# A change to a kernel

A Trainium2 kernel in Tile. Each change is traced through the code before it is run; then its result is given, and at the end why.

## The inputs

From the reference program:

~~~python
D_MODEL = 2048
BATCH = 1
SEQ = 1024
DEPTH = 1
N_MIXERS = 3
EXPAND = 2
D_INNER = EXPAND * D_MODEL
CHUNK = 128
A_GROUPS = 8
A_GROUP_DIM = D_INNER // A_GROUPS
B_GROUPS = 8
B_GROUP_DIM = D_INNER // B_GROUPS
POOL_WINDOWS = (2, 4, 8, 16)
C_GROUPS = len(POOL_WINDOWS)
C_GROUP_DIM = D_INNER // C_GROUPS
EPS = 1e-6
kernel_name = "hybrid_gmlp_fnet_pool_encoder"
_drawn_inputs = setup_inputs
def setup_inputs(seed: int = 0) -> dict:
    key = jax.random.key(seed)
    ks = jax.random.split(key, 20)
    na, nb, nc = _layers_of_kind(0), _layers_of_kind(1), _layers_of_kind(2)
    f32 = jnp.float32
    nrm = lambda k, shape, s: jax.random.normal(k, shape, f32) * s
    din = D_MODEL ** -0.5
    dout = D_INNER ** -0.5
    return {
        "x": jax.random.normal(ks[0], (BATCH, SEQ, D_MODEL), f32),
        "a_norm": 1.0 + nrm(ks[1], (na, D_MODEL), 0.05),
        "a_w_in": nrm(ks[2], (na, D_MODEL, 3 * D_INNER), din),
        "a_v_gain": 1.0 + nrm(ks[3], (na, D_INNER), 0.05),
        "a_w_s": nrm(ks[4], (na, A_GROUPS, CHUNK, CHUNK), 0.5 * CHUNK ** -0.5),
        "a_b_s": 1.0 + nrm(ks[5], (na, A_GROUPS, CHUNK), 0.1),
        "a_w_out": nrm(ks[6], (na, D_INNER, D_MODEL), dout),
        "b_norm": 1.0 + nrm(ks[7], (nb, D_MODEL), 0.05),
        "b_w_in": nrm(ks[8], (nb, D_MODEL, 2 * D_INNER), din),
        "b_w_mix": nrm(ks[9], (nb, B_GROUPS, B_GROUP_DIM, B_GROUP_DIM), B_GROUP_DIM ** -0.5),
        "b_w_out": nrm(ks[10], (nb, D_INNER, D_MODEL), dout),
        "c_norm": 1.0 + nrm(ks[11], (nc, D_MODEL), 0.05),
        "c_w_in": nrm(ks[12], (nc, D_MODEL, 2 * D_INNER), din),
        "c_w_mix": nrm(ks[13], (nc, C_GROUPS, C_GROUP_DIM, C_GROUP_DIM), C_GROUP_DIM ** -0.5),
        "c_scale": 1.0 + nrm(ks[14], (nc, D_INNER), 0.1),
        "c_w_out": nrm(ks[15], (nc, D_INNER, D_MODEL), dout),
        "final_norm": 1.0 + nrm(ks[16], (D_MODEL,), 0.05),
    }
def setup_inputs(seed=0):
    import zlib
    import numpy as np
    out = dict(_drawn_inputs(seed))
    spreads = {}
    factors = {'a_v_gain': 6.355}
    for name, (base, spread) in spreads.items():
        noise = np.random.default_rng([zlib.crc32(name.encode()), seed]).standard_normal(out[name].shape)
        drawn = base * np.exp(spread * noise) if base else spread * noise
        out[name] = __import__('jax').numpy.asarray(drawn.astype(out[name].dtype))
    for name, factor in factors.items():
        out[name] = (out[name] * factor).astype(out[name].dtype)
    return out
~~~

## The kernel

This version passes the check below.

~~~python
from contextlib import ExitStack
import concourse.bass as bass
import concourse.tile as tile
from concourse import mybir
from concourse._compat import with_exitstack
F32 = mybir.dt.float32
F32R = mybir.dt.float32r
AF = mybir.ActivationFunctionType
ALU = mybir.AluOpType
PSUM = bass.MemoryType.PSUM
DRAM = bass.MemoryType.DRAM
P = 128
EPS = 1e-6
A_OF = {1: (11, 1, 22), 2: (21, 1, 22), 3: (11,), 4: (22,), 5: (11, 1, 12), 6: (21, -1, 11), 7: (12, -1, 22)}
B_OF = {1: (11, 1, 22), 2: (11,), 3: (12, -1, 22), 4: (21, -1, 11), 5: (22,), 6: (11, 1, 12), 7: (21, 1, 22)}
IN_ORDER = (1, 2, 5, 4, 3, 7, 6)
FIRST_ORDER = (5, 3, 6, 1, 2, 4, 7)
OUT_ORDER = (3, 5, 2, 4, 1, 7, 6)
TO_C = {1: ((11, 1), (22, 1)), 2: ((21, 1), (22, -1)), 3: ((12, 1), (22, 1)), 4: ((11, 1), (21, 1)),
        5: ((12, 1), (11, -1)), 6: ((22, 1),), 7: ((11, 1),)}
DONE_AFTER = {3: (), 5: (12,), 2: (), 4: (21,), 1: (), 7: (11,), 6: (22,)}
@with_exitstack
def gmlp_kernel(ctx, tc, x, xT, g_in, w_in, gain, wsT, bsT, w_out, fnorm, out):
    nc = tc.nc
    S, D = x.shape
    E = w_out.shape[0]
    NCH = S // P
    HCH = NCH // 2
    HT = S // 2
    G = wsT.shape[0]
    C = E // G
    CB = C // P
    JI = D // P // 4
    JO = E // P // 4
    NV = G // 2
    Q = 32
    AHEAD, LOADS = 2, 3
    main = ctx.enter_context(tc.tile_pool(name="main", bufs=1))
    ps = ctx.enter_context(tc.tile_pool(name="ps", bufs=1, space=PSUM))
    dram = ctx.enter_context(tc.tile_pool(name="dram", bufs=1, space=DRAM))
    SLOTS = {"big": 25, "hl": 6, "sum": 3, "ax": 16}
    def slot(tag, name, dt=F32):
        return main.tile([P, 2, C], dt, tag=tag, name=name, bufs=SLOTS[tag])
    def bank_set(n, name):
        return [ps.tile([P, 2, 512], F32, tag=f"set{n}_{t}", name=f"{name}_{t}") for t in range(2)]
    def const(shape, name):
        return main.tile(shape, F32, tag=name, name=name)
    g_sb = const([P, D // P], "g_sb")
    nc.gpsimd.dma_start(out=g_sb, in_=g_in)
    bs_sb = const([P, G], "bs_sb")
    nc.gpsimd.dma_start(out=bs_sb, in_=bsT)
    mhalf = const([P, NCH], "mhalf")
    nc.gpsimd.memset(mhalf, -0.5)
    ws_sb = const([P, G, P], "ws_sb")
    rv = const([P, NCH], "rv")
    ssv = const([P, NCH, G], "ssv")
    ssv_t = const([P, NCH], "ssv_t")
    ss_t = const([P, NCH], "ss_t")
    rx = [const([P, HCH], f"rx{h}") for h in range(2)]
    m_all = const([P, NCH], "m_all")
    def inv_rms(ss, width, r):
        m = m_all if ss.shape[1] > 1 else main.tile([P, 1], F32, tag="m_inv", name="m_inv", bufs=2)
        nc.vector.tensor_scalar(out=m, in0=ss, scalar1=1.0 / width, scalar2=EPS, op0=ALU.mult, op1=ALU.add)
        nc.gpsimd.tensor_tensor(out=r, in0=m, in1=mhalf[:, : ss.shape[1]], op=ALU.pow)
    def split(raw, hi, lo):
        nc.scalar.activation(out=hi, in_=raw, func=AF.Copy)
        nc.vector.tensor_tensor(out=lo, in0=raw, in1=hi.bitcast(F32), op=ALU.subtract)
    def split_y(raw, hi, lo):
        rv_, hv = [t.rearrange("p u (q m t) -> p (u q) m t", m=HCH, t=Q) if t is raw else
                   t.rearrange("p a b -> p (a b)").rearrange("p (m n t) -> p n m t", m=HCH, t=Q) for t in (raw, hi)]
        nc.scalar.activation(out=hv, in_=rv_, func=AF.Copy)
        rm, hm, lm = rv_.rearrange("p n m t -> p m n t"), hv.rearrange("p n m t -> p m n t"), None
        lm = lo.rearrange("p a b -> p (a b)").rearrange("p (m n t) -> p m n t", m=HCH, t=Q)
        nc.vector.tensor_tensor(out=lm, in0=rm, in1=hm.bitcast(F32), op=ALU.subtract)
    def mm3(acc, ah, al, bh, bl, start, stop, on=False):
        nc.tensor.matmul(out=acc, lhsT=ah, rhs=bh, start=start, stop=False, skip_group_check=on)
        nc.tensor.matmul(out=acc, lhsT=ah, rhs=bl, start=False, stop=False, skip_group_check=on)
        nc.tensor.matmul(out=acc, lhsT=al, rhs=bh, start=False, stop=stop, skip_group_check=on)
    def combine(of, load, tag, name):
        if len(of) == 1:
            return load(of[0])
        a, b = load(of[0]), load(of[2])
        s = slot("sum", name)
        nc.vector.tensor_tensor(out=s, in0=a, in1=b, op=ALU.add if of[1] > 0 else ALU.subtract)
        return s
    strips = [((E + 2 * i * C), (E + (2 * i + 1) * C)) for i in range(NV)]
    strips += [(g * C, 2 * E + g * C) for g in range(G)]
    outs = [(0, C), (2 * C, 3 * C)]
    steps = [("in", s, p, j) for s in range(len(strips)) for p in (IN_ORDER if s else FIRST_ORDER) for j in range(JI)]
    n_in = len(steps)
    steps += [("out", s, p, j) for p in OUT_ORDER for s in range(len(outs)) for j in range(JO)]
    v_dram = [[dram.tile([P, HCH, C], F32, tag=f"v{g}_{h}", name=f"v{g}_{h}") for h in range(2)] for g in range(G)]
    y_dram = [[dram.tile([C, HT], F32, tag=f"y{g}_{h}", name=f"y{g}_{h}") for h in range(2)] for g in range(G)]
    a_dram = {(p, j): [dram.tile([P, 2, HT], F32, tag=f"a{p}_{j}{l}", name=f"a{p}_{j}{l}") for l in "hl"]
              for p in IN_ORDER for j in range(JI)}
    wraw, yraw, wparts, aparts = {}, {}, {}, {}
    hx = {}
    def load_w(step, block, us=None):
        kind, s, p, j = step
        mat, cols, n = (w_in, strips, JI) if kind == "in" else (w_out, outs, JO)
        key = (kind, s, 0 if kind == "in" else p, block, j)
        if key not in wraw or us is not None:
            k = ((block // 10 - 1) * n + j) * 2 * P
            col = cols[s][block % 10 - 1]
            if key not in wraw:
                wraw[key] = slot("big", "w_raw")
            order = "(u p) c -> p u c" if kind == "in" else "(p u) c -> p u c"
            src = mat[k:k + 2 * P, col:col + C].rearrange(order, p=P)
            us = slice(0, 2) if us is None else us
            nc.sync.dma_start(out=wraw[key][:, us], in_=src[:, us])
        return wraw[key]
    def load_y(step, block):
        _, _, p, j = step
        key = (p, block, j)
        if key not in yraw:
            g, b = divmod(((block % 10 - 1) * JO + j) * 2, CB)
            if g == G - 1 and halves_of_y[0] < 2 * G:
                work_all()
            yraw[key] = slot("big", "y_raw")
            nc.gpsimd.dma_start(
                out=yraw[key], in_=y_dram[g][block // 10 - 1][b * P:(b + 2) * P].rearrange("(p u) t -> p u t", p=P))
        return yraw[key]
    def prefetch(i):
        if i >= len(steps):
            return
        kind, s, p, j = step = steps[i]
        for block in B_OF[p][::2]:
            load_w(step, block)
        if kind == "in" and s > 0:
            parts = [slot("big", f"a_{l}", F32R) for l in ("hi", "lo")]
            for t, d in zip(parts, a_dram[p, j]):
                nc.sync.dma_start(out=t.bitcast(F32), in_=d)
            aparts[i] = parts
        if kind == "out" and s == 0:
            for block in A_OF[p][::2]:
                load_y(step, block)
    def feed_x(i):
        step = steps[i]
        of, j = A_OF[step[2]], step[3]
        key = lambda block: ((block % 10 - 1) * JI + j, block // 10 - 1)
        hi, lo = aparts[i] = [slot("ax", f"a_{l}", F32R) for l in ("hi", "lo")]
        g_of = lambda block, u: g_sb[:, key(block)[0] * 2 + u:key(block)[0] * 2 + u + 1]
        raw = hx[key(of[0])]
        if len(of) > 1 and of[0] % 10 != of[2] % 10:
            raw2, hs = hx[key(of[2])], slot("sum", "a_sum")
            for u in range(2):
                nc.scalar.activation(out=hs[:, u], in_=raw2[:, u], func=AF.Copy, scale=g_of(of[2], u))
                nc.vector.scalar_tensor_tensor(
                    out=hs[:, u], in0=raw[:, u], scalar=g_of(of[0], u), in1=hs[:, u], op0=ALU.mult, op1=ALU.add)
                if i == 0:
                    split(hs[:, u], hi[:, u], lo[:, u])
            if i:
                split(hs, hi, lo)
        else:
            if len(of) > 1:
                hs = slot("sum", "a_sum")
                nc.vector.tensor_tensor(
                    out=hs, in0=raw, in1=hx[key(of[2])], op=ALU.add if of[1] > 0 else ALU.subtract)
                raw = hs
            for u in range(2):
                nc.scalar.activation(out=hi[:, u], in_=raw[:, u], func=AF.Copy, scale=g_of(of[0], u))
                nc.vector.scalar_tensor_tensor(
                    out=lo[:, u], in0=raw[:, u], scalar=g_of(of[0], u), in1=hi[:, u].bitcast(F32),
                    op0=ALU.mult, op1=ALU.subtract)
        owed.append(zip((hi, lo), a_dram[step[2], j]))
        while len(owed) > (2 if i < n_first - 1 else 0):
            for t, d in owed.pop(0):
                nc.gpsimd.dma_start(out=d, in_=t.bitcast(F32))
    owed = []
    n_first = len(IN_ORDER) * JI
    def feed(i):
        if i >= len(steps):
            return
        kind, s, p, j = step = steps[i]
        if kind == "in" and s == 0:
            feed_x(i)
        elif kind == "out" and s == 0:
            raw = combine(A_OF[p], lambda b: load_y(step, b), "sum", "a_sum")
            tag = "big" if (p == OUT_ORDER[0] and j >= JO - 4) or (p == OUT_ORDER[-1] and j == JO - 1) else "ax"
            parts = [slot(tag, f"a_{l}", F32R) for l in ("hi", "lo")]
            split_y(raw, *parts)
            aparts[i] = parts
        elif kind == "out":
            aparts[i] = aparts[i - JO]
        raw = combine(B_OF[p], lambda b: load_w(step, b), "sum", "w_sum")
        wparts[i] = [slot("hl", f"w_{l}", F32R) for l in ("hi", "lo")]
        for us in (slice(0, 1), slice(1, 2)) if i == 0 else (slice(0, 2),):
            split(raw[:, us], *[t[:, us] for t in wparts[i]])
    soon, later = [], []
    def work(us=2.3):
        while soon or (later and us > 0):
            cost, what = (soon or later).pop(0)
            us -= cost
            what()
    def work_all():
        while soon or later:
            work(1e9)
    ones = slot("ax", "ones")
    nc.vector.memset(ones, 1.0)
    eye = ones[:, 1, :P]
    nc.gpsimd.affine_select(
        out=eye, in_=ones[:, 0, :P], pattern=[[-1, P]], compare_op=ALU.is_equal, fill=0.0, base=0, channel_multiplier=1)
    order_x = [jj for j in range(JI) for jj in (j, JI + j)]
    sums = {}
    def load_x(jj, h, us=None):
        if (jj, h) not in hx:
            hx[jj, h] = slot("big", "x_t")
        src = xT[jj * 2 * P:(jj + 1) * 2 * P, h * HT:(h + 1) * HT].rearrange("(u p) c -> p u c", p=P)
        us = slice(0, 2) if us is None else us
        nc.sync.dma_start(out=hx[jj, h][:, us], in_=src[:, us])
    def square_x(jj, h):
        sq = slot("ax", "sq_x")
        nc.scalar.activation(out=sq, in_=hx[jj, h], func=AF.Square)
        if h in sums:
            nc.vector.tensor_tensor(out=sums[h], in0=sums[h], in1=sq, op=ALU.add)
        else:
            sums[h] = sq
    def scale_x(h):
        sq = sums[h]
        nc.vector.tensor_tensor(out=sq[:, 0], in0=sq[:, 0], in1=sq[:, 1], op=ALU.add)
        ss_x = bank_set(0, f"ss_x{h}")[0]
        nc.tensor.matmul(out=ss_x[:, 0], lhsT=ones[:, 0, :P], rhs=sq[:, 0], start=True, stop=True)
        dv = sq[:, 1].rearrange("p (b c) -> p b c", c=P)
        nc.vector.tensor_tensor(
            out=dv, in0=ss_x[:, 0].rearrange("p (b c) -> p b c", c=P),
            in1=eye.rearrange("p (a c) -> p a c", a=1).broadcast_to([P, HCH, P]), op=ALU.mult)
        cs = slice(h * HCH, (h + 1) * HCH)
        nc.vector.tensor_reduce(out=ss_t[:, cs], in_=dv, axis=mybir.AxisListType.X, op=ALU.add)
        nc.vector.tensor_scalar(
            out=m_all[:, cs], in0=ss_t[:, cs], scalar1=1.0 / D, scalar2=EPS, op0=ALU.mult, op1=ALU.add)
        nc.gpsimd.tensor_tensor(out=rx[h], in0=m_all[:, cs], in1=mhalf[:, cs], op=ALU.pow)
    def first_step(i):
        if 2 <= i < 10:
            load_x(i - 2, 1)
        if i == 4:
            nc.gpsimd.dma_start(out=ws_sb, in_=wsT.rearrange("g q p -> q g p"))
        if 1 <= i < 17:
            h, n = divmod(i - 1, 8)
            square_x(order_x[n] if h == 0 else n, h)
        if i in (9, 17):
            scale_x(i // 10)
        if i in (10, 20):
            for t in range(2):
                later.append((0, lambda t=t, act=waiting[i // 10]: act(t)))
    waiting = {}
    nc.scalar.activation(out=m_all, in_=mhalf, func=AF.Copy)
    for us in (slice(0, 1), slice(1, 2)):
        load_x(0, 0, us)
        load_x(JI, 0, us)
        load_w(steps[0], B_OF[steps[0][2]][0], us)
    for j in range(1, JI):
        load_x(j, 0)
        load_x(JI + j, 0)
        if j < LOADS:
            prefetch(j)
    def finish_v(g, half, t, c, v, gains):
        if c == 0:
            sqs[0] = slot("ax", "sq_v")
        n = half * HCH + 2 * t + c
        nc.scalar.activation(out=sqs[0][:, c], in_=v[:, c], func=AF.Square, accum_out=ssv[:, n, g:g + 1])
        nc.vector.tensor_tensor(out=v[:, c], in0=v[:, c], in1=gains[:, g % 2], op=ALU.mult)
        if c == 1:
            nc.gpsimd.dma_start(out=v_dram[g][half][:, 2 * t:2 * t + 2], in_=v)
    sqs = {}
    def finish_rv():
        nc.vector.tensor_reduce(out=ssv_t, in_=ssv, axis=mybir.AxisListType.X, op=ALU.add)
        inv_rms(ssv_t, E, rv)
    spatial = {}
    def load_v(g, c):
        h, t = divmod(c, 2)
        spatial["v", c] = slot("ax", "v_raw")
        nc.gpsimd.dma_start(out=spatial["v", c], in_=v_dram[g][h][:, 2 * t:2 * t + 2])
    def prepare_spatial(g, c):
        vr = spatial.pop(("v", c))
        vp = [slot("ax", f"v_{l}", F32R) for l in ("hi", "lo")]
        split(vr, *vp)
        if c % 2 == 0:
            spatial["w"] = slot("ax", "ws_hl", F32R).rearrange("p a (l b) -> p a l b", l=4)
        ws = spatial["w"]
        for u in range(2):
            n = 2 * c + u
            at = 2 * (c % 2) + u
            wh, wl = ws[:, 0, at], ws[:, 1, at]
            nc.scalar.activation(out=wh, in_=ws_sb[:, g], func=AF.Copy, scale=rv[:, n:n + 1])
            nc.vector.scalar_tensor_tensor(
                out=wl, in0=ws_sb[:, g], scalar=rv[:, n:n + 1], in1=wh.bitcast(F32),
                op0=ALU.mult, op1=ALU.subtract)
            spatial[n] = wh, wl, vp[0][:, u], vp[1][:, u]
    def apply_spatial(g, half, n_set, prod):
        banks = bank_set(n_set, f"sv{g}_{half}")
        for m in range(HCH):
            sv = banks[m // 2][:, m % 2]
            wh, wl, vh, vl = spatial[half * HCH + m]
            mm3(sv, wh, wl, vh, vl, True, True)
        for m in range(HCH):
            sv = banks[m // 2][:, m % 2]
            y = prod[m // 2][:, m % 2]
            nc.vector.scalar_tensor_tensor(
                out=y, in0=sv, scalar=bs_sb[:, g:g + 1], in1=y, op0=ALU.add, op1=ALU.mult)
        for m in range(HCH):
            later.append((0.8, lambda m=m: finish_y(g, half, m, prod[m // 2][:, m % 2])))
    def spatial_step(k, g, cs, n_set):
        for c, at in enumerate((0, 1, 4, 6)):
            if k == at:
                load_v(g, c)
        for c, at in enumerate((2, 3, 6, 8)):
            if k == at:
                prepare_spatial(g, c)
        if k in (6, 10):
            work(0)
            half = k // 10
            apply_spatial(g, half, n_set[half], cs[11 + 10 * half])
    yts = {}
    def finish_y(g, half, m, y):
        if m == 0:
            yts[0] = [slot("ax", f"y_t{n}").rearrange("p a (b c) -> p (a b) c", c=P) for n in range(2)]
        yv = y.rearrange("t (n b c) -> t n b c", n=2, c=Q)
        for n in range(2):
            nc.vector.transpose(out=yts[0][n][:, :, m * Q:(m + 1) * Q], in_=yv[:, n])
        if m == HCH - 1:
            yd = y_dram[g][half].rearrange("(n b c) t -> n c b t", n=2, c=Q)
            for n in range(2):
                for q in range(P // Q):
                    nc.gpsimd.dma_start(out=yd[n, :, :, q * P:(q + 1) * P], in_=yts[0][n][q * Q:(q + 1) * Q])
            halves_of_y[0] += 1
    halves_of_y = [0]
    def products(i, banks, fresh, ms=range(4)):
        _, _, p, j = steps[i]
        (ah, al), (bh, bl) = aparts[i], wparts[i]
        last = j == (JI if i < n_in else JO) - 1
        at = [t.rearrange("p a (m c) -> p a m c", c=P) if i < n_in else
              t.rearrange("p a b -> p (a b)").rearrange("p (m a c) -> p a m c", a=2, c=P) for t in (ah, al)]
        for u in range(2):
            for m in ms:
                mm3(banks[m // 2][:, m % 2], at[0][:, u, m], at[1][:, u, m], bh[:, u], bl[:, u],
                    fresh and j == 0 and u == 0, last and u == 1, not fresh)
    def advance(i):
        prefetch(i + LOADS)
        feed(i + AHEAD)
    for i in range(AHEAD):
        feed(i)
    i = 0
    before = None
    for s in range(len(strips)):
        is_v = s < NV
        g = s - NV
        a = (s - 1) % 2
        b = 1 - a
        sets, cs, gains = {}, {}, None
        mixing = g, cs, (b, a)
        if is_v:
            gains = slot("ax", "gain_b")
            load_gains = lambda s=s, gains=gains: nc.gpsimd.dma_start(
                out=gains.rearrange("p a b -> p (a b)"),
                in_=gain[:, 2 * s * C:2 * (s + 1) * C].broadcast_to([P, 2 * C]))
        def act(block, t, src, s=s, g=g, is_v=is_v, cs=cs, gains=gains):
            half, n = block // 10 - 1, block % 10 - 1
            d = cs[block][t]
            for c in range(2):
                at = 2 * t + c
                nc.scalar.activation(
                    out=d[:, c], in_=src[:, c], func=AF.Gelu_apprx_tanh if is_v or n == 0 else AF.Silu,
                    scale=rx[half][:, at:at + 1])
            if is_v:
                for c in range(2):
                    later.append((0.7, lambda c=c: finish_v(2 * s + n, half, t, c, d, gains)))
            elif block in (11, 22):
                u = cs[10 * (half + 1) + 1][t]
                gt = cs[10 * (half + 1) + 2][t]
                soon.append((1.2, lambda: nc.vector.tensor_tensor(out=u, in0=u, in1=gt, op=ALU.mult)))
        def end_of(p, banks, s=s, cs=cs, act=act):
            for t in range(2):
                if s == 0 and p in (5, 1):
                    if t == 0 and p == 5:
                        cs["u"] = [slot("ax", f"u{t}") for t in range(2)]
                    if p == 5:
                        soon.append((0, lambda t=t: nc.scalar.activation(
                            out=cs["u"][t], in_=banks[t], func=AF.Copy, scale=-1.0)))
                    else:
                        soon.append((1.2, lambda t=t: nc.vector.tensor_tensor(
                            out=cs["u"][t], in0=cs["u"][t], in1=banks[t], op=ALU.add)))
                elif p == 1:
                    if t == 0:
                        cs["u"] = [slot("ax", f"u{t}") for t in range(2)]
                    soon.append((0, lambda t=t: nc.scalar.activation(out=cs["u"][t], in_=banks[t], func=AF.Copy)))
                elif p in (2, 5):
                    soon.append((1.2, lambda t=t: nc.vector.tensor_tensor(
                        out=cs["u"][t], in0=cs["u"][t], in1=banks[t], op=ALU.subtract)))
                    if s == 0:
                        soon.append((1.2, lambda t=t: nc.vector.tensor_tensor(
                            out=cs[22][t], in0=cs[22][t], in1=cs["u"][t], op=ALU.add)))
                        waiting[2] = lambda t: act(22, t, cs[22][t])
                elif s == 0 and p == 6:
                    if t == 0:
                        cs[22] = [slot("ax", f"c22_{t}") for t in range(2)]
                    soon.append((0, lambda t=t: nc.scalar.activation(out=cs[22][t], in_=banks[t], func=AF.Copy)))
                elif p in (4, 3):
                    block = 21 if p == 4 else 12
                    if t == 0:
                        cs[block] = [slot("ax", f"c{block}_{t}") for t in range(2)]
                    if s == 0 and p == 3:
                        soon.append((0, lambda t=t: nc.scalar.activation(out=cs[12][t], in_=banks[t], func=AF.Copy)))
                        waiting[1] = lambda t: act(12, t, cs[12][t])
                    else:
                        soon.append((0, lambda t=t, block=block: act(block, t, banks[t])))
                else:
                    block = 11 if p == 7 else 22
                    if t == 0:
                        us = cs["u"]
                        new = s > 0 and p == 7
                        cs[block] = [slot("ax", f"c{block}_{t}") for t in range(2)] if new else us
                    def last(t=t, block=block):
                        nc.vector.tensor_tensor(out=cs[block][t], in0=us[t], in1=banks[t], op=ALU.add)
                        act(block, t, cs[block][t])
                    soon.append((1.2, last))
        for p in IN_ORDER if s else FIRST_ORDER:
            fresh = p in (1, 2, 5)
            if s == 0:
                work(0)
            if fresh:
                sets[p] = bank_set(b if p == (2 if s else 1) else a, f"m{p}")
            chain = sets[{4: 2, 7: 2, 3: 5, 6: 5}.get(p, p)]
            for j in range(JI):
                advance(i)
                if is_v and i % n_first == 6:
                    load_gains()
                if not is_v and p in (7, 6):
                    spatial_step(4 * IN_ORDER.index(p) + j - 20, *mixing)
                elif p == 1 and s > NV:
                    spatial_step(8 + j, *before)
                products(i, chain, fresh)
                if s == 0:
                    first_step(i)
                work(2.3 if s else 1.4)
                i += 1
            end_of(p, chain)
            if p == 2 and s == NV:
                work_all()
                finish_rv()
        before = mixing
    NB = D // C
    xv, ov = [r.rearrange("(h t u p) d -> h t p u d", h=2, t=2, p=P) for r in (x, out)]
    sso = [main.tile([P, HCH, NB], F32, tag=f"sso{h}", name=f"sso{h}") for h in range(2)]
    acc = {}
    fn_b = []
    finished = []
    def init_acc(s, block):
        if (s, block) in acc:
            return
        acc[s, block] = [slot("big", f"o{block}_{t}") for t in range(2)]
        col = outs[s][block % 10 - 1]
        for t in range(2):
            nc.gpsimd.dma_start(out=acc[s, block][t], in_=xv[block // 10 - 1, t, :, :, col:col + C])
    def add_to(s, block, sign, t, banks):
        d = acc[s, block][t]
        nc.vector.tensor_tensor(out=d, in0=d, in1=banks[t], op=ALU.add if sign > 0 else ALU.subtract)
    def squares(s, block, t, cs=(0, 1)):
        n = outs[s][block % 10 - 1] // C
        h = block // 10 - 1
        sq = slot("sum", "sq_o")
        for c in cs:
            nc.scalar.activation(out=sq[:, c], in_=acc[s, block][t][:, c], func=AF.Square,
                                 accum_out=sso[h][:, 2 * t + c, n:n + 1])
    def times_fn(s, block, t, cs=(0, 1)):
        n = outs[s][block % 10 - 1] // C
        for c in cs:
            d = acc[s, block][t][:, c]
            nc.vector.tensor_tensor(out=d, in0=d, in1=fn_b[n // 2][:, n % 2], op=ALU.mult)
    ros, last_block = {}, {}
    def scale_rows(h, m):
        ss = main.tile([P, 1], F32, tag="ss", name="ss", bufs=4)
        ro = main.tile([P, 1], F32, tag="ro", name="ro", bufs=4)
        nc.vector.tensor_reduce(out=ss, in_=sso[h][:, m], axis=mybir.AxisListType.X, op=ALU.add)
        inv_rms(ss, D, ro)
        ros[h, m] = ro
    def finish_rows(h, m):
        ro = ros.pop((h, m))
        for s in range(2):
            for n in range(2):
                block = 10 * (h + 1) + n + 1
                d = acc[s, block][m // 2][:, m % 2]
                if (s, block) == (1, 22):
                    d = last_block[m]
                if n == s:
                    nc.vector.tensor_scalar(out=d, in0=d, scalar1=ro, scalar2=None, op0=ALU.mult)
                else:
                    nc.scalar.activation(out=d, in_=d, func=AF.Copy, scale=ro)
                col = outs[s][n]
                nc.sync.dma_start(out=ov[h, m // 2, :, m % 2, col:col + C], in_=d)
    n_set = a
    for p in OUT_ORDER:
        for s in range(len(outs)):
            n_set ^= 1
            banks = bank_set(n_set, f"o{p}_{s}")
            last = p == OUT_ORDER[-1] and s == 1
            for j in range(JO):
                if j == JO // 2:
                    for block, _ in TO_C[p]:
                        init_acc(s, block)
                    if p == OUT_ORDER[-2] and s == 1:
                        for n in range(2):
                            fn_b.append(slot("ax", f"fn_b{n}"))
                            nc.gpsimd.dma_start(
                                out=fn_b[n].rearrange("p a b -> p (a b)"),
                                in_=fnorm[:, 2 * n * C:2 * (n + 1) * C].broadcast_to([P, 2 * C]))
                        for s_, block in finished:
                            for t in range(2):
                                later.append((1.4, lambda s_=s_, block=block, t=t: times_fn(s_, block, t)))
                    if p == OUT_ORDER[-1] and s == 1:
                        for m in range(HCH):
                            later.append((0.3, lambda m=m: scale_rows(0, m)))
                        for m in range(HCH):
                            later.append((0.9, lambda m=m: finish_rows(0, m)))
                if p == OUT_ORDER[0] and s == 0 and j < 3:
                    spatial_step(8 + j, *before)
                advance(i)
                if not last or j < JO - 2:
                    products(i, banks, True)
                work(2.3 if s == 1 else 0.6 if len(A_OF[p]) > 1 else 1.1)
                i += 1
            if last:
                work_all()
                for m in range(HCH):
                    for ii in (i - 2, i - 1):
                        products(ii, banks, True, (m,))
                    block = DONE_AFTER[p][0]
                    d = acc[s, block][m // 2][:, m % 2]
                    nc.vector.tensor_tensor(out=d, in0=d, in1=banks[m // 2][:, m % 2], op=ALU.add)
                    squares(s, block, m // 2, (m % 2,))
                    if m % 2 == 0:
                        scaled = slot("hl", "o_fn")
                    n = outs[s][block % 10 - 1] // C
                    nc.vector.tensor_tensor(out=scaled[:, m % 2], in0=d, in1=fn_b[n // 2][:, n % 2], op=ALU.mult)
                    last_block[m] = scaled[:, m % 2]
                    scale_rows(1, m)
                    finish_rows(1, m)
                continue
            due = [(1.2, lambda s=s, block=block, sign=sign, t=t, banks=banks: add_to(s, block, sign, t, banks))
                   for t in range(2) for block, sign in TO_C[p]]
            for block in DONE_AFTER[p]:
                finished.append((s, block))
                for t in range(2):
                    due.append((0, lambda s=s, block=block, t=t: squares(s, block, t)))
                    if fn_b:
                        due.append((1.4, lambda s=s, block=block, t=t: times_fn(s, block, t)))
            later[:0] = due
def kernel(**inputs):
    import numpy as _np
    import concourse.bacc as _bacc
    import concourse.tile as _tile
    from concourse import mybir as _mybir
    from concourse.bass_utils import run_bass_kernel_spmd as _run
    x = _np.asarray(inputs["x"])[0]
    d = x.shape[1]
    laid = {
        "x": x,
        "xT": x.T,
        "g_in": _np.asarray(inputs["a_norm"])[0].reshape(d // P, P).T,
        "w_in": _np.asarray(inputs["a_w_in"])[0],
        "gain": _np.asarray(inputs["a_v_gain"]),
        "wsT": _np.asarray(inputs["a_w_s"])[0].transpose(0, 2, 1),
        "bsT": _np.asarray(inputs["a_b_s"])[0].T,
        "w_out": _np.asarray(inputs["a_w_out"])[0],
        "fnorm": _np.asarray(inputs["final_norm"]).reshape(1, d),
    }
    nc = _bacc.Bacc("TRN2", target_bir_lowering=False, num_devices=1)
    arrays, args = {}, []
    for name, a in laid.items():
        a = _np.ascontiguousarray(a)
        arrays[f"in_{name}"] = a
        args.append(nc.dram_tensor(f"in_{name}", a.shape, _mybir.dt.from_np(a.dtype), kind="ExternalInput").ap())
    args.append(nc.dram_tensor("out", x.shape, _mybir.dt.float32, kind="ExternalOutput").ap())
    with _tile.TileContext(nc) as tc:
        gmlp_kernel(tc, *args)
    r = _run(nc, [arrays], core_ids=[0])
    return r.results[0]["out"].reshape(inputs["x"].shape)
~~~

## The check

Each version is built for the chip and then run in the instruction-level simulator with its race detector on. The run must end, and the outputs must be finite and agree with the reference within bounds. A version can fail by a data race, a semaphore race, a deadlock, NaN or inf, wrong values, a read of memory that it has not written, or a refusal by the build. The simulator fills memory that was never written with NaN and refuses most reads of bytes that still belong to an earlier tile. Tile gives a tile its slot at its first write; tiles of one tag take their slots in the order in which the code first writes them, while other ready work may be reordered; a deadlock over slots is found when the kernel is built. The race detector takes semaphore waits and drains, with what follows from them, as order. Queue order serves between TensorE's matmuls and transposes, except in the row-tile case below; on another engine it does not order a compute instruction's write after an earlier compute instruction's read, whatever the distance. It also counts as data races, when nothing orders them, two engines on one PSUM bank and 32-partition quadrant, reads included; two matmuls from different row tiles of one tiling mode into one bank and quadrant; and two Pool instructions in which different Q7 cores both read or both write the same 16 partitions, the cores being counted from each operand's start partition. A wait on an engine's compute instruction covers its earlier compute instructions. Most reads of SBUF or PSUM bytes last written under another tensor's name are refused, padding included.

## Change 1, to the kernel above

~~~diff
--- before.py
+++ after.py
@@ -15,6 +15,8 @@
 B_OF = {1: (11, 1, 22), 2: (11,), 3: (12, -1, 22), 4: (21, -1, 11), 5: (22,), 6: (11, 1, 12), 7: (21, 1, 22)}
 IN_ORDER = (1, 2, 5, 4, 3, 7, 6)
 FIRST_ORDER = (5, 3, 6, 1, 2, 4, 7)
+DEEP = (2, 5)
+REST_ORDER = (1, 4, 3, 7, 6)
 OUT_ORDER = (3, 5, 2, 4, 1, 7, 6)
 TO_C = {1: ((11, 1), (22, 1)), 2: ((21, 1), (22, -1)), 3: ((12, 1), (22, 1)), 4: ((11, 1), (21, 1)),
         5: ((12, 1), (11, -1)), 6: ((22, 1),), 7: ((11, 1),)}
@@ -38,7 +40,7 @@
     main = ctx.enter_context(tc.tile_pool(name="main", bufs=1))
     ps = ctx.enter_context(tc.tile_pool(name="ps", bufs=1, space=PSUM))
     dram = ctx.enter_context(tc.tile_pool(name="dram", bufs=1, space=DRAM))
-    SLOTS = {"big": 25, "hl": 6, "sum": 3, "ax": 16}
+    SLOTS = {"big": 21, "hl": 6, "sum": 3, "ax": 20}
     def slot(tag, name, dt=F32):
         return main.tile([P, 2, C], dt, tag=tag, name=name, bufs=SLOTS[tag])
     def bank_set(n, name):
@@ -86,29 +88,38 @@
     strips = [((E + 2 * i * C), (E + (2 * i + 1) * C)) for i in range(NV)]
     strips += [(g * C, 2 * E + g * C) for g in range(G)]
     outs = [(0, C), (2 * C, 3 * C)]
-    steps = [("in", s, p, j) for s in range(len(strips)) for p in (IN_ORDER if s else FIRST_ORDER) for j in range(JI)]
+    HT2 = HT // 2
+    steps = [("in", s, p, j) for s in range(2) for p in (IN_ORDER if s else FIRST_ORDER) for j in range(JI)]
+    for s in range(2, len(strips), 2):
+        steps += [("deep", s, (p, q), j) for p in DEEP for q in IN_ORDER for j in range(JI // 2)]
+        steps += [("in", s + n, p, j) for n in range(2) for p in REST_ORDER for j in range(JI)]
     n_in = len(steps)
     steps += [("out", s, p, j) for p in OUT_ORDER for s in range(len(outs)) for j in range(JO)]
     v_dram = [[dram.tile([P, HCH, C], F32, tag=f"v{g}_{h}", name=f"v{g}_{h}") for h in range(2)] for g in range(G)]
     y_dram = [[dram.tile([C, HT], F32, tag=f"y{g}_{h}", name=f"y{g}_{h}") for h in range(2)] for g in range(G)]
     a_dram = {(p, j): [dram.tile([P, 2, HT], F32, tag=f"a{p}_{j}{l}", name=f"a{p}_{j}{l}") for l in "hl"]
               for p in IN_ORDER for j in range(JI)}
+    d_dram = {(p, q): [dram.tile([P, 2, C], F32, tag=f"d{p}_{q}{l}", name=f"d{p}_{q}{l}") for l in "hl"]
+              for p in DEEP for q in IN_ORDER}
     wraw, yraw, wparts, aparts = {}, {}, {}, {}
     hx = {}
     def load_w(step, block, us=None):
         kind, s, p, j = step
-        mat, cols, n = (w_in, strips, JI) if kind == "in" else (w_out, outs, JO)
-        key = (kind, s, 0 if kind == "in" else p, block, j)
+        mat, cols, n = (w_out, outs, JO) if kind == "out" else (w_in, strips, JI)
+        key = (kind, s, 0 if kind == "in" and not (s > 1 and (p, block) == (6, 11)) else p, block, j)
         if key not in wraw or us is not None:
             k = ((block // 10 - 1) * n + j) * 2 * P
             col = cols[s][block % 10 - 1]
             if key not in wraw:
                 wraw[key] = slot("big", "w_raw")
-            order = "(u p) c -> p u c" if kind == "in" else "(p u) c -> p u c"
+            order = "(p u) c -> p u c" if kind == "out" else "(u p) c -> p u c"
             src = mat[k:k + 2 * P, col:col + C].rearrange(order, p=P)
             us = slice(0, 2) if us is None else us
             nc.sync.dma_start(out=wraw[key][:, us], in_=src[:, us])
         return wraw[key]
+    def load_deep(step, block):
+        _, s, (p, q), j = step
+        return load_w(("deep", s + block % 10 - 1, p, 2 * (block // 10 - 1) + j), 11 if p == 2 else 22)
     def load_y(step, block):
         _, _, p, j = step
         key = (p, block, j)
@@ -124,11 +135,17 @@
         if i >= len(steps):
             return
         kind, s, p, j = step = steps[i]
-        for block in B_OF[p][::2]:
-            load_w(step, block)
-        if kind == "in" and s > 0:
+        if kind == "deep":
+            for block in B_OF[p[1]][::2]:
+                load_deep(step, block)
+        else:
+            for block in B_OF[p][::2]:
+                load_w(step, block)
+        if kind == "deep" and j > 0:
+            aparts[i] = aparts[i - 1]
+        elif kind == "deep" or (kind == "in" and s > 0):
             parts = [slot("big", f"a_{l}", F32R) for l in ("hi", "lo")]
-            for t, d in zip(parts, a_dram[p, j]):
+            for t, d in zip(parts, d_dram[p] if kind == "deep" else a_dram[p, j]):
                 nc.sync.dma_start(out=t.bitcast(F32), in_=d)
             aparts[i] = parts
         if kind == "out" and s == 0:
@@ -182,7 +199,10 @@
             aparts[i] = parts
         elif kind == "out":
             aparts[i] = aparts[i - JO]
-        raw = combine(B_OF[p], lambda b: load_w(step, b), "sum", "w_sum")
+        if kind == "deep":
+            raw = combine(B_OF[p[1]], lambda b: load_deep(step, b), "sum", "w_sum")
+        else:
+            raw = combine(B_OF[p], lambda b: load_w(step, b), "sum", "w_sum")
         wparts[i] = [slot("hl", f"w_{l}", F32R) for l in ("hi", "lo")]
         for us in (slice(0, 1), slice(1, 2)) if i == 0 else (slice(0, 2),):
             split(raw[:, us], *[t[:, us] for t in wparts[i]])
@@ -300,10 +320,10 @@
         for m in range(HCH):
             later.append((0.8, lambda m=m: finish_y(g, half, m, prod[m // 2][:, m % 2])))
     def spatial_step(k, g, cs, n_set):
-        for c, at in enumerate((0, 1, 4, 6)):
+        for c, at in enumerate((0, 1, 4, 5)):
             if k == at:
                 load_v(g, c)
-        for c, at in enumerate((2, 3, 6, 8)):
+        for c, at in enumerate((2, 3, 6, 7)):
             if k == at:
                 prepare_spatial(g, c)
         if k in (6, 10):
@@ -324,6 +344,28 @@
                     nc.gpsimd.dma_start(out=yd[n, :, :, q * P:(q + 1) * P], in_=yts[0][n][q * Q:(q + 1) * Q])
             halves_of_y[0] += 1
     halves_of_y = [0]
+    raws = {}
+    def whole(i):
+        _, _, p, j = steps[i]
+        raws[p, j] = slot("ax", "a_raw")
+        hi, lo = aparts[i]
+        nc.vector.tensor_tensor(out=raws[p, j], in0=hi.bitcast(F32), in1=lo.bitcast(F32), op=ALU.add)
+    def deep_parts(p, q):
+        of = A_OF[q]
+        hi, lo = [slot("ax", f"d_{l}", F32R).rearrange("p a (b c) -> p (a b) c", c=HT2) for l in ("hi", "lo")]
+        def block(b, j):
+            return raws[p, 2 * (b % 10 - 1) + j][:, :, (b // 10 - 1) * HT2:(b // 10) * HT2]
+        if len(of) > 1:
+            both = slot("sum", "d_sum").rearrange("p a (b c) -> p (a b) c", c=HT2)
+            for j in range(2):
+                nc.vector.tensor_tensor(out=both[:, 2 * j:2 * j + 2], in0=block(of[0], j), in1=block(of[2], j),
+                                        op=ALU.add if of[1] > 0 else ALU.subtract)
+            split(both, hi, lo)
+        else:
+            for j in range(2):
+                split(block(of[0], j), hi[:, 2 * j:2 * j + 2], lo[:, 2 * j:2 * j + 2])
+        for t, d in zip((hi, lo), d_dram[p, q]):
+            nc.gpsimd.dma_start(out=d.rearrange("p a (b c) -> p (a b) c", c=HT2), in_=t.bitcast(F32))
     def products(i, banks, fresh, ms=range(4)):
         _, _, p, j = steps[i]
         (ah, al), (bh, bl) = aparts[i], wparts[i]
@@ -334,17 +376,69 @@
             for m in ms:
                 mm3(banks[m // 2][:, m % 2], at[0][:, u, m], at[1][:, u, m], bh[:, u], bl[:, u],
                     fresh and j == 0 and u == 0, last and u == 1, not fresh)
+    def deep_product(i, bank, fresh):
+        j = steps[i][3]
+        (ah, al), (bh, bl) = [[t.rearrange("p a (b c) -> p (a b) c", c=HT2) for t in aparts[i]], wparts[i]]
+        for u in range(2):
+            for m in range(2):
+                t = slice(m * P, (m + 1) * P)
+                mm3(bank[:, m], ah[:, 2 * j + u, t], al[:, 2 * j + u, t], bh[:, u], bl[:, u],
+                    fresh and j == 0 and u == 0, j == 1 and u == 1, not fresh)
+    when = [0.0]
+    for step in steps:
+        when.append(when[-1] + (0.5 if step[0] == "deep" else 1.0))
+    fetched, fed = [LOADS], [AHEAD]
     def advance(i):
-        prefetch(i + LOADS)
+        while fetched[0] < len(steps) and when[fetched[0]] <= when[i] + LOADS:
+            prefetch(fetched[0])
+            fetched[0] += 1
         feed(i + AHEAD)
     for i in range(AHEAD):
         feed(i)
     i = 0
+    deep = {}
+    def deep_stage(s, n_set):
+        nonlocal i
+        tiles = {}
+        for n, p in enumerate(DEEP):
+            for q in IN_ORDER:
+                fresh = q in (1, 2, 5)
+                if fresh:
+                    n_s, t = {(0, 1): (n_set, 0), (0, 2): (n_set, 1), (0, 5): (1 - n_set, 0),
+                              (1, 1): (1 - n_set, 1), (1, 2): (n_set, 0), (1, 5): (n_set, 1)}[n, q]
+                    tiles[q] = ps.tile([P, 2, 512], F32, tag=f"set{n_s}_{t}", name=f"d{p}_{q}")
+                bank = tiles[{4: 2, 7: 2, 3: 5, 6: 5}.get(q, q)]
+                for j in range(JI // 2):
+                    advance(i)
+                    if n == 0 and s > NV:
+                        at = {(1, 0): 8, (1, 1): 9, (2, 0): 10}.get((q, j))
+                        if at:
+                            spatial_step(at, *before)
+                    deep_product(i, bank, fresh)
+                    work(0.1 if j else 0)
+                    i += 1
+                end_deep(p, q, bank)
+            if n == 0 and s == NV:
+                work_all()
+                finish_rv()
+    def end_deep(p, q, bank):
+        if q == 1:
+            deep["u"] = slot("ax", "d_u")
+            soon.append((0, lambda u=deep["u"]: nc.scalar.activation(out=u, in_=bank, func=AF.Copy)))
+        elif q in (2, 5):
+            soon.append((1.2, lambda u=deep["u"]: nc.vector.tensor_tensor(out=u, in0=u, in1=bank, op=ALU.subtract)))
+        elif q in (4, 3):
+            d = deep[p, 21 if q == 4 else 12] = slot("ax", f"d{p}")
+            soon.append((0, lambda: nc.scalar.activation(out=d, in_=bank, func=AF.Copy)))
+        else:
+            u = deep["u"]
+            d = deep[p, 11 if q == 7 else 22] = slot("ax", f"d{p}") if q == 7 else u
+            soon.append((1.2, lambda: nc.vector.tensor_tensor(out=d, in0=u, in1=bank, op=ALU.add)))
     before = None
     for s in range(len(strips)):
         is_v = s < NV
         g = s - NV
-        a = (s - 1) % 2
+        a = (s - 1) % 2 if s < 2 else (s // 2 + s % 2 + 1) % 2
         b = 1 - a
         sets, cs, gains = {}, {}, None
         mixing = g, cs, (b, a)
@@ -370,7 +464,25 @@
                 soon.append((1.2, lambda: nc.vector.tensor_tensor(out=u, in0=u, in1=gt, op=ALU.mult)))
         def end_of(p, banks, s=s, cs=cs, act=act):
             for t in range(2):
-                if s == 0 and p in (5, 1):
+                if s > 1:
+                    n = s % 2 + 1
+                    d2, d5 = deep[2, 10 * (t + 1) + n], deep[5, 10 * (t + 1) + n]
+                    if p == 1:
+                        for block, d in ((11, d5), (22, d2)):
+                            c = slot("ax", f"c{block}_{t}")
+                            cs.setdefault(block, []).append(c)
+                            soon.append((1.2, lambda t=t, c=c, d=d: nc.vector.tensor_tensor(
+                                out=c, in0=banks[t], in1=d, op=ALU.subtract)))
+                    else:
+                        block = {4: 21, 3: 12, 7: 11, 6: 22}[p]
+                        if p in (4, 3):
+                            cs.setdefault(block, []).append(d2 if p == 4 else d5)
+                        def add(t=t, block=block):
+                            c = cs[block][t]
+                            nc.vector.tensor_tensor(out=c, in0=c, in1=banks[t], op=ALU.add)
+                            act(block, t, c)
+                        soon.append((1.2, add))
+                elif s == 0 and p in (5, 1):
                     if t == 0 and p == 5:
                         cs["u"] = [slot("ax", f"u{t}") for t in range(2)]
                     if p == 5:
@@ -413,30 +525,37 @@
                         nc.vector.tensor_tensor(out=cs[block][t], in0=us[t], in1=banks[t], op=ALU.add)
                         act(block, t, cs[block][t])
                     soon.append((1.2, last))
-        for p in IN_ORDER if s else FIRST_ORDER:
-            fresh = p in (1, 2, 5)
+        if s > 1 and s % 2 == 0:
+            deep_stage(s, b)
+        for p in FIRST_ORDER if s == 0 else IN_ORDER if s == 1 else REST_ORDER:
+            fresh = p in (1, 2, 5) or (s > 1 and p in (4, 3))
             if s == 0:
                 work(0)
             if fresh:
-                sets[p] = bank_set(b if p == (2 if s else 1) else a, f"m{p}")
-            chain = sets[{4: 2, 7: 2, 3: 5, 6: 5}.get(p, p)]
+                second = (1,) if s == 0 else (2,) if s == 1 else (4,)
+                sets[p] = bank_set(b if p in second else a, f"m{p}")
+            chain = sets[p if fresh else {4: 2, 7: 2, 3: 5, 6: 5}[p] if s < 2 else {7: 4, 6: 3}[p]]
             for j in range(JI):
                 advance(i)
-                if is_v and i % n_first == 6:
+                if is_v and (p, j) == (3, 0):
                     load_gains()
                 if not is_v and p in (7, 6):
-                    spatial_step(4 * IN_ORDER.index(p) + j - 20, *mixing)
-                elif p == 1 and s > NV:
+                    spatial_step(j if p == 7 else 4 + j, *mixing)
+                elif p == 1 and s > NV and s % 2:
                     spatial_step(8 + j, *before)
                 products(i, chain, fresh)
+                if s == 1 and p in DEEP:
+                    whole(i)
                 if s == 0:
                     first_step(i)
                 work(2.3 if s else 1.4)
                 i += 1
             end_of(p, chain)
-            if p == 2 and s == NV:
+            if s == 1 and p in DEEP:
+                for q in IN_ORDER:
+                    later.append((2.3, lambda p=p, q=q: deep_parts(p, q)))
+            if s == 1 and p == 6:
                 work_all()
-                finish_rv()
         before = mixing
     NB = D // C
     xv, ov = [r.rearrange("(h t u p) d -> h t p u d", h=2, t=2, p=P) for r in (x, out)]
@@ -447,7 +566,7 @@
     def init_acc(s, block):
         if (s, block) in acc:
             return
-        acc[s, block] = [slot("big", f"o{block}_{t}") for t in range(2)]
+        acc[s, block] = [slot("ax" if s == 1 and block in (11, 22) else "big", f"o{block}_{t}") for t in range(2)]
         col = outs[s][block % 10 - 1]
         for t in range(2):
             nc.gpsimd.dma_start(out=acc[s, block][t], in_=xv[block // 10 - 1, t, :, :, col:col + C])
~~~

### Trace

1. Hunks.
- `DEEP`, `REST_ORDER`: new orders.
- `SLOTS`: big 25→21, ax 16→20, same total.
- `steps`: 28 "deep" steps, then 2×20 "in" steps per strip pair; new `d_dram`.
- `load_w`, `load_deep`, `prefetch`, `feed`: new keys and big loads.
- `spatial_step`: load 3 at k=5, prepare 3 at k=7.
- `whole`, `deep_parts`: ax `raws`, written out to `d_dram`.
- `deep_product`, `advance`, `deep_stage`, `end_deep`: single PSUM tiles, ax results.
- `a`, `end_of`, product loop: new chains, gains and `finish_rv` moved.
- `init_acc`: four accumulators go to ax.

2. Shapes. JI=4, JO=8, C=HT=512, HT2=256, HCH=4, NV=4, 12 strips. Deep weights: sub-block 11 of p=2 is strip s, quad j, `11`; sub-block 22 is strip s+1, quad 2+j. With p=5, `22` gives k=(4+j')·256 and `cols[s][1]`, matching `B_OF[5]`. `deep_parts` stacks 2j+u, and `deep_product` reads `ah[:, 2 * j + u, t]`. Output block 10(t+1)+n is token quarter t, strip s+n-1. `banks[t]` holds m=2t,2t+1, the same quarter. Indices agree.

3. Inner Strassen. Chain 2,4 gives C21; continuing with 7 gives M2+M4+M7. u=M1-M2-M5, where M2 is subtracted before q=4 writes, since `work` drains `soon` after the matmuls of q=5, j=0. u+bank gives M1+M4-M5+M7=C11. Chain 5,3,6 plus u gives M1-M2+M3+M6=C22. Correct.

4. Outer Strassen for s>1. c11=M1-M5 and c22=M1-M2. Product 4 is fresh, and d2+M4=C21 in place. Does the in-place write precede the read of d2 for c22? That subtract is emitted at p=4, j=0, the add at p=3, j=0, so the read comes first. Chain 4,7 holds M4+M7, so c11 is complete; chain 3,6 holds M3+M6, so c22 is complete. Each m has its own 512-column bank, so one `start` clears no other group.

5. Prefetch. At i=56, the first deep step, steps with `when` ≤59 are fetched, up to 62; `feed(i+2)` is always behind that. Is `d_dram` written before it is prefetched? Step 56 is fetched at i=53 (strip 1, p=6, j=1). `deep_parts(2,*)` is queued at i=36 at cost 2.3, so one runs per step. Ahead in `later` are strip 0's last eight `finish_v` (four steps at budget 2.3 or fewer, from i=28). The seven run at i=36..42. `deep_parts(5,*)` is queued at i=40 and runs at about i=43..49. Every `d_dram[2,*]` write is emitted before i=53, and `work_all()` at i=55 precedes the p=5 reads.

6. Gains. Strip 0 loads at i=4, before the first act at i=10. Strip 1 loads at (3,0), i=44; `finish_v` of block 21 is queued behind `deep_parts` in that step's `work`, after the load. For s=2 the order is `load_gains()`, `products`, `work`, so block 21's `finish_v` also follows the load.

7. `rv`. At s=4, after n=0, `work_all()` drains strip 3's `finish_v`, then `finish_rv()` runs. First use is `prepare_spatial` at p=7, j=2.

8. PSUM tags. s=2: a=0, b=1, n_set=1. Deep tiles take set1_0, set1_1, set0_0, then set0_1, set1_0, set1_1. set1_0 (q=1) was copied at q=2; set1_1 (chain 2,4,7) was read at q=6, j=0 of n=0. Strip 2: p=1 on set0, p=4 and 7 on set1, p=3 and 6 on set0. Strip 3 has a=1: p=1 on set1, whose last read was emitted at p=6, j=0.
Spatial for s=4 (a=1, b=0): k=6 uses set0, chain 4,7, already read. k=10 uses set1, at strip 5 p=1, j=2; strip 5 has a=0, so p=1 is on set0. Free.
For s=5 the k=10 set is 0, met in the deep stage of s=6 (a=0, n_set=1) at (q=2, j=0), while deep holds set1_0 and set1_1; set0_0 is taken at q=5, afterwards. At s=8, a=1, n_set=0, strip 7 has a=1: set1, again apart. s=11 has a=0; the out phase starts on `n_set ^= 1`=1, and k=10 uses 0. No tag is wanted twice.

9. ax in strip 1. `raws` p=2: 4 tiles from i=32 to 42; p=5: 4 from i=36 to 49. At i=42..44: raws 8, u 2, `d_hi/lo` 2 to 4, c21 2, gains 1: at most 17. The `d_hi/lo` tiles free themselves by DMA. At i=48..52: raws 4 until 49, c21 and c12 waiting for `finish_v` 4, u 2, gains 1, c11 2, `sq_v`: about 14. Under 20.

10. ax in a gate strip, even s=6. After deep: d2×4, d5×4 = 8. Left from strip 5: c21 until `finish_y` of half 1, queued at (q=2, j=0). `work(0.1 if j else 0)` pops one item per j=1 step, 14 over the stage. The queue holds four `finish_y` of half 0 (queued at p=6, j=2, mostly drained there) and four of half 1, all done within the stage. p=1 end: +4 =12. c21 and c12 reuse d tiles. p=7: v_raw 0, 1 → 14; k=2: vp 2, ws 1, free v_raw → peak 17, 16; k=3: peak 18, 17. End of p=7: at k=4 `load_v` runs before `work`, 18; then `u*gt` frees c12 (2) → 16. k=5: 17. k=6: vp 2 and ws 1 → 20, free v_raw → 19. Recount of the base: strip 7's four d tiles, c11 2, c22 2, c21 2 = 10; half-0 operands 5; v_raw 2 =17; +3 =20. Exactly the limit.

11. After that peak: `apply_spatial` half 0 frees 5 once its matmuls finish; `finish_y` takes 2 `y_t`; k=7 takes vp 2. Count 19-5+2+2=18. The matmuls need nothing emitted later. Is any other ax tile held? `ones` was last read in `scale_x`; c12 was freed at k=4; gate strips have no gains. Tight, but no cycle follows.

12. Deep stage of s=6, early: c21 2, half-1 operands 5, c11 and `y_t` draining 4, `d_u`: 12. Late: 8 results. For s=2→3 (v strips): 12, gains 1 to 2, `sq_v`; low.

13. big in deep. Raw weights for p: 4 blocks×2 = 8 tiles. Lookahead of six deep steps spans up to four q: 8 a-tiles. At the turn to p=5, six ahead of q=7 j=0 reach (5,2): blocks 11 and 12 are last used at q=6, 21 and 22 at q=7; 8 old, +4 new, a-tiles 8 =20, less those already fed. Within 21.

14. big in "in" steps, s>1. Keys with 0: p=1 loads 11, 22 (8). p=4 loads 21 and frees 11, since p=6 reloads under its own key; p=3 loads 12: held 22, 21, 12 =12. p=7 frees 21, 22; p=6 loads 11. A-tiles: four steps ×2 =8. Peak about 12+1+8=21 or less, as fed tiles leave two steps ahead. At deep→p=1 the remnants are 11 and 12 (≤4), 6 new weights, about 10 a-tiles; about 20.

15. Out phase. Accumulators number 16, 12 in big against 21, leaving 9 as 25-16 did; before p=2 only blocks 12, 22, 11 exist, and s=1 11/22 now sit in ax. ax: 16 parts plus 4 accumulators =20, equal to the old 16 of 16. `fn_b` and the "big" part exceptions keep their old balance. At p=3, s=0, ax gains 4 slots of room until s=1, j=4.

16. Operands. `whole` reads two SBUF tiles from partition 0; the new subtracts in `end_deep` and `end_of` take one PSUM input each. Legal. Rounding grows slightly through the second Strassen level on hi/lo fp32 operands.

17. Weighing. No wrong index, early read or shared bank appears. The riskiest point is slot exhaustion: ax reaches 20 of 20 at `prepare_spatial` k=6 in even strips, closed by `u*gt` freeing c12 at k=4, and big runs near 21. A miscount of one could deadlock at build. Forecast: it passes, deadlock being the next most likely.

Verdict before the run: it passes the check (chance of passing: 62 in 100).

### Result

The version deadlocked.

~~~text
DeadlockException: Deadlock detected!
Tile w_raw_572 (needed by I-573, InstDMACopy from kernel.py::118) is waiting for a slot of tag 'big' of pool 'main' (bufs=21); all of that tag's slots are held by w_raw_201, w_raw_210, w_raw_216, w_raw_255, w_raw_384, w_raw_433, w_raw_480, w_raw_525, x_t_197, x_t_199, x_t_206, x_t_208, x_t_212, x_t_214, x_t_218, x_t_220, x_t_379, x_t_424, x_t_474, x_t_520, x_t_567.
If the tiles on a line above must be live at the same time, raise bufs= for their tag or give some of them another tag.
  line 692, in kernel: with _tile.TileContext(nc) as tc:
~~~

## Trying a fix

`w_raw_572` waits for one of 21 `big` slots, held by 13 `x_t` and 8 `w_raw`. In strip 0 `load_x` keeps eight half-0 tiles and, by i=6, five half-1 tiles. Weights 22 take four slots, two of block 12 remain, and two of block 11 are in. The third block-11 weight waits, and feed(10), which would free more, needs it. All inputs reach 16+8=24, so `"big": 21` set it off; the trace counted `big` in no early strip. A repair needs four slots until product 1 is fed. Block 11 of x fits: its tiles go first, while `ax` has four new slots. Strip 1 has the same slip: 16 weights plus 8 a-tiles is 24 in code order, so block 11 is reloaded for product 6 there too.

~~~diff
--- before.py
+++ after.py
@@ -107,5 +107,5 @@
         kind, s, p, j = step
         mat, cols, n = (w_out, outs, JO) if kind == "out" else (w_in, strips, JI)
-        key = (kind, s, 0 if kind == "in" and not (s > 1 and (p, block) == (6, 11)) else p, block, j)
+        key = (kind, s, 0 if kind == "in" and not (s > 0 and (p, block) == (6, 11)) else p, block, j)
         if key not in wraw or us is not None:
             k = ((block // 10 - 1) * n + j) * 2 * P
@@ -225,5 +225,5 @@
     def load_x(jj, h, us=None):
         if (jj, h) not in hx:
-            hx[jj, h] = slot("big", "x_t")
+            hx[jj, h] = slot("ax" if h == 0 and jj < JI else "big", "x_t")
         src = xT[jj * 2 * P:(jj + 1) * 2 * P, h * HT:(h + 1) * HT].rearrange("(u p) c -> p u c", p=P)
         us = slice(0, 2) if us is None else us
~~~

Strip 0 then peaks at 20 of 21 in `big`, and `ax` at about 19 of 20 before the four x tiles leave at i=10 to 13. Strip 1 peaks at 12 weights plus 8 a-tiles, 20. The risk is what this deadlock hid: `ax` reaches 20 of 20 at k=6 in even gate strips, and the second Strassen level adds rounding. Both recounts hold, so passing is likelier than not. Chance of passing: 77 in 100.

The patched version passed the check.

The run confirms that the build and the check pass; the patched version was not run on a chip. The patch cures the fault by giving four x tiles to `ax`, with no order added. "Strip 1 has the same slip" is false: its 24 is a count in code order, but earlier products release the older a-tiles, so 16 weights and one step's two a-tiles can proceed. That hunk costs four block-11 reloads, and no run tested it alone. "A repair needs four slots" is false too: the count in code order, 24, is three above 21, so the fourth slot is the spare that leaves `big` at 20 of 21.

## Why change 1 failed

The rule that decides is stated with the check: tiles of one tag are first written in code order. Other ready work may run ahead, but a full tag deadlocks when every release depends on the waiting write. Before the change, `"big": 25` protected these lines: 24 tiles are live in code order once all x tiles are loaded, in product 6, which leaves one slot spare.

On a chip. The build stops while the instructions are being ordered, so no program exists and nothing reaches a chip.

The trace in hindsight. No step counted big in strip 0. Step 1 noted "big 25→21, ax 16→20, same total". Steps 13 to 15 then counted only "big in deep", "big in "in" steps, s>1" and the out phase. The trace assumed that a shrunk tag is at risk only where the diff adds code. Step 17's "big runs near 21" is therefore false for strip 0, where the count reaches 24.

The printed code showed it. `load_x` uses `slot("big", "x_t")`, eight tiles before the loop and eight more in `first_step`. `FIRST_ORDER` with `A_OF` and `B_OF` keeps x block 12 and weight block 22 until p=7, while p=6 needs weight blocks 11 and 12 together.

The risk ranked first, ax at 20 of 20 in `prepare_spatial`, is not the reported fault. The patched version keeps those lines and builds.

Three other steps, 8, 5 and 9, hold false figures that do not bear on the fault. Step 8 says "s=11 has a=0", but `(s // 2 + s % 2 + 1) % 2` gives a=1, so the out phase starts on set 0 and k=10 uses set 1; the two sets are still apart. Step 5 counts eight `finish_v` from i=28, where only the four of block 11 remain. It also runs `deep_parts(2,*)` at i=36..42, but at i=36 and i=40 the two subtracts in `soon` cost 2.4 of the budget 2.3. So the seven run between i=37 and i=44 and `deep_parts(5,*)` at i=45..51, still before i=53. Step 9's end points for `raws`, 42 and 49, move to 44 and 51.

To carry over. When a change lowers the slot count of a tag, list every `slot` call of that tag and count live tiles in each phase, including phases that the diff leaves untouched. For each tile over the limit, in the order of first writes, check whether any holder's last reader can run without it.
